# A change to a kernel

A Trainium2 kernel in raw Bass. Each change is traced through the code before it is run; then its result is given, and at the end why.

## The inputs

From the reference program:

~~~python
D_MODEL = 1024
BATCH = 1
SEQ = 512
DEPTH = 2
HEAD_DIM = 64
ROPE_THETA = 10000.0
EPS = 1e-6
N_MIXERS = 2
DIL_GROUPS = ((128, 1), (512, 4), (2048, 16))
N_DIL_GROUPS = len(DIL_GROUPS)
DIL_HEADS = D_MODEL // HEAD_DIM
DIL_WIDTH = DIL_HEADS * HEAD_DIM
DIL_IN = 3 * N_DIL_GROUPS * DIL_WIDTH + DIL_WIDTH
DIFF_HEADS = D_MODEL // HEAD_DIM // 2
DIFF_QK_DIM = HEAD_DIM
DIFF_V_DIM = 2 * HEAD_DIM
DIFF_WIDTH = DIFF_HEADS * DIFF_V_DIM
DIFF_QK_WIDTH = 2 * DIFF_HEADS * DIFF_QK_DIM
DIFF_IN = 2 * DIFF_QK_WIDTH + 2 * DIFF_WIDTH
Q_BLOCK = 128
N_DIL_LAYERS = (DEPTH + 1) // 2
N_DIFF_LAYERS = DEPTH // 2
MEM_LEN = 256
MIX_WIDTH = D_MODEL
ML_HEADS = 4
ML_WIDTH = MIX_WIDTH // 2
ML_HD = ML_WIDTH // ML_HEADS
ML_CHUNK = 64
RG_WIDTH = MIX_WIDTH - ML_WIDTH
RG_BLOCKS = 4
RG_BW = RG_WIDTH // RG_BLOCKS
RG_CONV = 4
RG_C = 8.0
IN_COLS = 4 * ML_WIDTH + 2 * ML_HEADS + 2 * RG_WIDTH
SW_HEADS = 16
SW_KV_HEADS = 4
SW_HD = D_MODEL // SW_HEADS
SW_WINDOW = 128
X_HEADS = 4
def setup_inputs(seed=0):
    out = dict(first_inputs(seed))
    for name, value in second_inputs(seed + 1).items():
        if name != "x":
            out[name + "_2"] = value
    return out
def setup_inputs(seed=0):
    import zlib
    import numpy as np
    out = dict(_drawn_inputs(seed))
    spreads = {}
    factors = {'diff_lambda_q2': 3.062,
     'diff_lambda_k2': 8.0,
     'ev_conv_b_2': 3.679,
     'ev_rg_ba_2': 8.0,
     'ev_rg_bx_2': 8.0,
     'od_sinks_2': 3.437,
     'g_mix_post_2': 4.487,
     'g_x_pre_2': 4.908,
     'g_x_post_2': 4.224,
     'g_mem_2': 3.17,
     'g_ff_pre_2': 4.633,
     'g_ff_post_2': 4.893}
    for name, (base, spread) in spreads.items():
        noise = np.random.default_rng([zlib.crc32(name.encode()), seed]).standard_normal(out[name].shape)
        drawn = base * np.exp(spread * noise) if base else spread * noise
        out[name] = __import__('jax').numpy.asarray(drawn.astype(out[name].dtype))
    for name, factor in factors.items():
        out[name] = (out[name] * factor).astype(out[name].dtype)
    return out
~~~

## The kernel

This version passes the check below. Parts that the changes do not touch are left out, as marked.

~~~python
import math
from contextlib import ExitStack
import numpy as np
import concourse.bass as bass
from concourse import mybir
F32 = mybir.dt.float32
F32R = mybir.dt.float32r
BF16 = mybir.dt.bfloat16
I32 = mybir.dt.int32
ALU = mybir.AluOpType
ACT = mybir.ActivationFunctionType
AX = mybir.AxisListType.X
S = 512
# ... lines 14 to 24 left out
D_RING, G_RING = 5, 4
# ... lines 26 to 32 left out
    at = 0
# ... lines 34 to 39 left out
NCOLS = _cols()
# ... lines 41 to 43 left out
BASE = {}
_at = 0
for _n, _c in PHASE_TILES:
    BASE[_n] = _at
    _at += _c
N_TILES = _at
N_D = BASE["dil_out"]
GAINS_POST = {"dil": 0, "diff": 1, "ev": 2, "sw": 3, "x0": 4, "x1": 5, "ff0": 6, "ff1": 7}
def build(nc, x, mem, positions, tiles, cols, post, consts, masks, maskd_in, rgw, out, upto="all"):
    ctx = ExitStack()
    with ctx:
        def sb(name, shape, dt=F32):
            return ctx.enter_context(nc.sbuf_tensor(name, shape, dt))
        def sem(name):
            return ctx.enter_context(nc.semaphore(name))
        H = sb("H", [P, TT, D])
        F = sb("F", [P, KT, S])
        uh = sb("uh", [P, KT, S], F32R)
        ul = sb("ul", [P, KT, S], F32R)
# ... lines 63 to 69 left out
        pos = sb("pos", [P, S], I32)
        colv = sb("colv", [P, NCOLS])
# ... lines 72 to 78 left out
        hid_sb = sb("hid_sb", [P, 2, 2, 4, S], F32R)
# ... lines 80 to 86 left out
        PS = ctx.enter_context(nc.psum_tensor("PS", [P, 8, 512], F32))
# ... lines 88 to 90 left out
        Tps = PS[:, TB0:TB0 + 2, :].rearrange("p b n -> p (b n)")
        loaded = [[sem(f"half_tile_loaded_{s}_{h}") for h in range(2)] for s in range(2)]
        hi_ready = sem("hi_ready")
# ... lines 94 to 100 stand in the diff
        mem_in = sem("mem_in")
        out_done = sem("out_done")
        keys_mirrored = [sem("keys_mirrored_0"), sem("keys_mirrored_1")]
# ... lines 104 to 116 left out
        xn_ready = sem("xn_ready")
        tr_ready = sem("tr_ready")
        uh_ready = sem("uh_ready")
        u_ready = sem("u_ready")
# ... lines 121 to 140 left out
        head_done = sem("head_done")
# ... lines 142 to 148 left out
        class Count:
            def __init__(self):
                self.n = {}
            def get(self, key):
                return self.n.get(key, 0)
            def add(self, key, k=1):
                self.n[key] = self.n.get(key, 0) + k
# ... lines 156 to 159 left out
        n_tiles = N_TILES if upto == "all" else BASE[upto] + dict(PHASE_TILES)[upto]
        def slot_of(n):
            return n % D_RING if n < N_D else (n - N_D) % G_RING
        def w_of(part, slot):
            if slot == G_RING:
                return w5[:, int(part is wl), :]
            return part[:, slot, :]
# ... lines 167 to 172 stand in the diff
        def draw(a): return wk(512 * (a % 2))
        def swp(a): return wk(15360 + 512 * (a % 2))
        def dq(p, g): return wk(1024 + 512 * (3 * p + g))
# ... lines 176 to 217 left out
        def sraw(a): return wk(512 * (a % 2))
# ... lines 219 to 222 left out
        def sq_(t): return wk(3072 + 512 * t)
# ... lines 224 to 247 left out
        dspare, spare = stat[:, 124:125], stat[:, 125:126]
# ... lines 249 to 259 left out
        PLAIN, MOVED, MOVED_MEM = [0, 1, 2, 3, 4, 5, 6, 7], [0, 1, 7, 2, 3, 4, 5, 6], [0, 1, 7, 2, 5, 6, 3, 4]
# ... lines 261 to 268 left out
        def early(heads):
            first = [(0, t, k) for k in range(heads) for t in range(3)] + [(0, 3, k) for k in range(heads)]
            return first + [(0, t, k) for k in range(heads, 7) for t in range(TT)]
# ... lines 272 to 288 left out
        def _(sp):
            def load(n, s, again=True):
                src = tiles[n] if isinstance(n, int) else tiles[bass.ds(n, 1)].rearrange("a p n -> (a p) n")
                for h in range(2):
                    hc = slice(512 * h, 512 * h + 512)
# ... lines 294 to 303 stand in the diff
            sp.dma_start(maskn[:, :], masks).then_inc(masks_in, 16)
            sp.dma_start(maskd[:, :], maskd_in.bitcast(BF16)).then_inc(masks_in, 16)
            sp.dma_start(pos[:, :], positions.partition_broadcast(P)).then_inc(masks_in, 16)
            sp.dma_start(rgw_sb[:, :, :], rgw).then_inc(masks_in, 16)
            def swap_halves(src, a, evac):
                sp.wait_ge(lin_evac, evac)
                for at in range(0, P, 32):
                    to = at ^ 32
                    sp.dma_start(swp(a)[to:to + 32, :], src[at:at + 32, :]).then_inc(halves_swapped[a % 2], 16)
            for n in range(2, 5):
                load(n, n % 2)
            with sp.Fori(0, HP) as i:
                for j in range(10):
                    load(i * 10 + (j + 5), (j + 5) % 2)
                    if j < 6:
                        swap_halves(draw(j), j, i * 10 + (j + 1))
            for n in range(N_D + 5, BASE["diff"] + 5):
                load(n, n % 2)
            with sp.Fori(0, HP) as i:
                for j in range(4):
                    n = i * 4 + (BASE["diff"] + j + 5)
                    load(n, (BASE["diff"] + j + 5) % 2)
                    if j < 2:
                        swap_halves(fraw(j), j, i * 4 + (LIN["diff"] + j + 1))
            def loads(first, end):
                with sp.Fori(0, (end - first) // 2) as i:
                    for s in range(2):
                        load(i * 2 + (first + s), (first + s) % 2)
                if (end - first) % 2:
                    load(end - 1, (end - 1) % 2)
# ... lines 334 to 346 stand in the diff
                loads(BASE["diff_out"] + 5, n_tiles)
# ... lines 348 to 361 stand in the diff
            def rests(first, end):
                turns = (end - first) // G_RING
                if turns:
                    with pool.Fori(0, turns) as i:
                        for j in range(G_RING):
# ... lines 367 to 378 stand in the diff
        @block.tensor
        def _(pe):
            c = Count()
            def three(out, hi_w, lo_w, hi_x, lo_x, start, stop, w_is_lhs=True):
                for m, (w, v) in enumerate(((hi_w, hi_x), (hi_w, lo_x), (lo_w, hi_x))):
                    a, b = (w, v) if w_is_lhs else (v, w)
                    last = nc.tensor.matmul(out, a, b, start=start and m == 0, stop=stop and m == 2)
                return last
            def feature_tile(n, slot, bank, lin, width=S, first_u=None, taken=lin_evac, leaves=False, at=0):
                wait(pe, taken, lin - 1)
                for k in range(KT):
# ... lines 390 to 396 stand in the diff
                    if leaves and k < KT - 1:
                        last.then_inc(rows_read, 1)
                last.then_inc(tile_used, 1)
            def norm_transposes(nt):
                for t in range(nt):
                    pe.wait_ge(xn_ready, c.add("xn"))
# ... lines 403 to 407 left out
            def half_transposes(half, banks=PLAIN):
                for t in range(2):
                    pe.wait_ge(xn_ready, c.add("xn"))
# ... lines 411 to 416 left out
            def half_tiles(n, half, u0, banks, parts=[(m, 0, KT) for m in range(4)]):
                cs = slice(256 * half, 256 * half + 256)
                for m, k0, k1 in parts:
                    slot = slot_of(n + m)
                    for k in range(k0, k1):
                        if half == 0 and k % 4 == 0:
                            pe.wait_ge(lo_ready, (n + m) * 2 + k // 4 + 1)
                        if m == 0:
                            pe.wait_ge(u_ready, u0 + max(k, 2) + 1)
                        ks = slice(k * P, (k + 1) * P)
                        last = three(PS[:, banks[m], cs], w_of(wh, slot)[:, ks], w_of(wl, slot)[:, ks],
# ... lines 428 to 430 left out
            def first_tiles(n, u0, taken=y_copied, evacuated=None, banks=PLAIN):
                half_tiles(n, 0, u0, banks, [(0, 0, KT), (1, 0, KT), (2, 0, KT), (3, 0, 4)])
                pe.wait_ge(taken, c.get("out") if evacuated is None else evacuated)
# ... lines 434 to 451 left out
            def tok_block(n, slot0, K, banks, u0=None, free=None, rows=None, t0=0):
                xh, xl = rows or (uh, ul)
                for j in range(K // 2):
                    slot = (slot0 + j) % G_RING
                    for t, b in enumerate(banks):
                        if free is not None and j == 0:
                            wait(pe, y_evac, free(t))
                        for kk in range(2):
# ... lines 460 to 462 left out
                            if u0 is not None and t == 0:
                                pe.wait_ge(u_ready, u0 + k + 1)
# ... lines 465 to 471 left out
            def last_tokens(n, piece, turn_rows, begun=0, order=FORTH):
# ... lines 473 to 482 left out
                for at, (t, j) in enumerate(((2, 0), (3, 0), (2, 1), (3, 1), (2, 2), (2, 3), (3, 2), (3, 3))):
# ... lines 484 to 487 left out
                    elif t == 3:
                        last.then_inc(tile_used, 1)
                return u0
            def begin(n, u0, pieces, banks=MOVED):
                for nb, t, k in pieces:
                    at = n + 4 * nb
                    slot, ts, ws = slot_of(at + k // 2), slice(t * P, (t + 1) * P), slice(k % 2 * 512, k % 2 * 512 + 512)
                    if nb or t in (0, 2):
                        pe.wait_ge(lo_ready, 2 * at + k + 1)
                        pe.wait_ge(u_ready, u0 + k + 1)
                    ins = three(PS[:, banks[4 * nb + t], :], w_of(wh, slot)[:, ws], w_of(wl, slot)[:, ws], uh[:, k, ts],
# ... lines 499 to 501 left out
                    elif nb == 0 and k == KT - 1:
                        ins.then_inc(bank_done, 1)
            def out_projection(name, begun=0, mem=False, free=None):
                c.add("out", 8)
                n = BASE[name]
                banks = out_banks(begun, mem)
                if not begun:
                    tok_block(n, slot_of(n), KT, [t for t in range(TT)], u0=8 * (c.add("u") - 1))
# ... lines 510 to 512 left out
                def piece(t, j):
                    slot, ts = slot_of(n + j), slice(t * P, (t + 1) * P)
                    for kk in range(2):
                        k, ws = 2 * j + kk, slice(kk * 512, kk * 512 + 512)
                        last = three(PS[:, banks[4 + t], :], w_of(wh, slot)[:, ws], w_of(wl, slot)[:, ws], uh[:, k, ts],
                                     ul[:, k, ts], k == 0, k == KT - 1, w_is_lhs=False)
                    return last
                def turn_rows():
# ... lines 521 to 527 stand in the diff
                heads = [slice(0, 64), slice(64, 128)]
                parts = [(PS[:, banks[h], lo - (n - 1) * P:2 * P],
                          dq(ap, 0)[h64, n * P:hi], dk(ap, 0)[h64, lo:hi], True, True)
                         for h, h64 in enumerate(heads)]
                parts += [(PS[32 * r:32 * r + 32, banks[h], 128 + g * P:128 + g * P + hi // 4],
                           dq(ap, g)[h64, n * P + 32 * r:n * P + 32 * r + 32], dk(ap, g)[h64, r:hi:4], True, True)
                          for g in (1, 2) for r in range(4) for h, h64 in enumerate(heads)]
# ... lines 535 to 543 left out
            def dil_pv(A, ap):
# ... lines 545 to 547 left out
                heads = [slice(0, 64), slice(64, 128)]
                for n in range(TT):
                    for h, h64 in enumerate(heads):
# ... lines 551 to 553 left out
                for n in range(1, TT):
                    for h, h64 in enumerate(heads):
# ... lines 556 to 558 left out
                for g in (1, 2):
                    for r in range(4):
                        for h, h64 in enumerate(heads):
# ... lines 562 to 566 left out
            def dil_stage(L, A, par):
                ap = 1 - par
                for j in range(10):
                    if L is not None:
                        feature_tile(L * 10 + j, j % D_RING, j % 2, L * 10 + j,
                                     first_u=u_dil if isinstance(L, int) and L == 0 and j == 0 else None,
                                     leaves=isinstance(L, int) and L == 7 and j == 9)
# ... lines 574 to 583 left out
                    if L is not None and j >= 7:
                        a = j - 1
                        pe.wait_ge(lin_evac, L * 10 + (a + 1))
# ... lines 587 to 591 left out
            def dil_last(A, par):
# ... lines 593 to 595 left out
                pe.wait_ge(lin_evac, LIN["diff"])
# ... lines 597 to 624 left out
            def diff_transposes(A, p, u):
                if u == 3 and not (isinstance(A, int) and A in (0, 7)):
                    pe.wait_ge(head_done, A)
                transposes(A * 4 + (UNIT["diff"] + u), PS[:, TB0, :],
                           [fsm(u)[:, 0, m * P:(m + 1) * P] for m in range(u + 1)])
            def diff_values(A, p, u):
                pe.wait_ge(pt_ready, A * 4 + (UNIT["diff"] + u + 1))
# ... lines 632 to 636 left out
            def diff_outputs(A):
                pe.wait_ge(y_taken, A + 9)
                if isinstance(A, int) and A == 7:
                    pe.wait_ge(head_done, A)
# ... lines 641 to 648 left out
            def diff_stage(L, A, par):
                ap = 1 - par
                former = A is not None and not (isinstance(A, int) and A == 0)
                for j in range(4):
                    if isinstance(L, int) and L == 0:
                        if j == 0:
                            first_tiles(BASE["diff"], u_diff, banks=MOVED)
                    else:
                        feature_tile(L * 4 + (BASE["diff"] + j), (slot_of(BASE["diff"]) + j) % G_RING, j % 2,
                                     L * 4 + (LIN["diff"] + j), leaves=isinstance(L, int) and L == 7 and j == 3)
# ... lines 659 to 666 left out
                    if A is not None:
                        if j == 0:
                            if isinstance(A, int) and A == 0:
                                pe.wait_ge(lin_evac, LIN["diff"] + 4)
                            pe.wait_ge(aux_taken, A * 3 + (AUX["diff"] + 2))
                        diff_scores(A, ap, j)
                    if j == 3:
                        pe.wait_ge(lin_evac, L * 4 + (LIN["diff"] + 3))
# ... lines 675 to 677 left out
                    if former and j == 3:
                        pe.wait_ge(pt_ready, A * 4 + (UNIT["diff"] + 3))
                        diff_outputs(A - 1)
            def diff_last():
                n, u0 = BASE["diff_out"], 8 * (c.add("u") - 1)
                pe.wait_ge(lin_evac, LIN["ev"])
# ... lines 684 to 686 left out
                pe.wait_ge(aux_taken, AUX["ev"])
# ... lines 688 to 702 left out
                pe.wait_ge(max_ready, 7 * 4 + (UNIT["diff"] + 4))
# ... lines 704 to 724 left out
            def attend(name, units, between=None, tiles=None):
# ... lines 726 to 732 left out
                def unit_scores(n):
                    if "tile" in units[n]:
                        pe.wait_ge(lin_evac, units[n]["tile"])
# ... lines 736 to 762 left out
            if on("ev"):
# ... lines 764 to 768 left out
                        feature_tile(b + m, slot_of(b + m), m % 2, LIN["ev"] + m, leaves=m == 24)
# ... lines 770 to 776 left out
                def ml_scores(k):
                    h, n = k // 4, k % 4
                    pe.wait_ge(lin_evac, LIN["ev"] + 11 + 4 * h)
# ... lines 780 to 783 left out
                def ml_values(k):
                    h, n = k // 4, k % 4
                    pe.wait_ge(pt_ready, U + k + 1)
                    if n == 0:
                        pe.wait_ge(y_taken, 16 + h)
                        pe.wait_ge(aux_taken, AUX["ev"] + h + 1)
                    chain(PS[:, 6, n * P:(n + 1) * P], [(ev_(h)[:, m, :], ept(k)[:, m * P:(m + 1) * P])
                                                        for m in range(n + 1)]).then_inc(pv_done, 1)
                for m in range(25):
# ... lines 793 to 808 left out
                    if m >= 12 and m % 4 == 0:
                        h = m // 4 - 3
                        pe.wait_ge(lin_evac, LIN["ev"] + m)
                        wait(pe, aux_taken, AUX["ev"] + h)
# ... lines 813 to 823 left out
                n, u_out = BASE["ev_out"], 8 * (c.add("u") - 1)
                pe.wait_ge(lin_evac, LIN["ev"] + 25)
                begin(n, u_out, EV_EARLY[0:2], MOVED_MEM)
                pe.wait_ge(aux_taken, AUX["ev"] + 4)
# ... lines 828 to 841 left out
            if on("ev_out"):
                u_mem = out_projection("ev_out", 6, mem=True)
            def cross(l, u0):
                name = f"x{l}"
                b, L0 = BASE[name], LIN[name]
                for m in range(8):
                    feature_tile(b + m, slot_of(b + m), m % 2, L0 + m, width=MEM, at=MEM,
                                 first_u=u0 if m == 0 else None)
                pe.wait_ge(y_copied, c.get("out"))
                for nb in range(2):
                    n = b + 8 + 4 * nb
                    tok_block(n, slot_of(n), KT, [2 + 2 * nb, 3 + 2 * nb], t0=2)
                    if nb == 0:
                        pe.wait_ge(lin_evac, L0 + 8)
# ... lines 856 to 864 left out
                def tiles(at):
                    for m in ((4, 5), (6,), (7,))[at]:
                        feature_tile(n + m, slot_of(n + m), m % 2, L0 + 8 + m)
                    if at == 0:
                        pe.wait_ge(lin_evac, L0 + 8 + 4)
# ... lines 870 to 880 left out
            def mlp(l, u0):
                name = f"ff{l}"
                b, s0 = BASE[name], slot_of(BASE[name])
# ... lines 884 to 898 left out
                def down_last(par):
                    n = b + 60
                    pe.wait_ge(hid_ready, f0 + 32)
                    def piece(t, at):
                        if t == 1 and at == 0:
                            pe.wait_ge(y_evac, y0 + 56)
                        slot, ts = slot_of(n + at), slice(t * P, (t + 1) * P)
# ... lines 906 to 934 left out
            if on("sw"):
                b = BASE["sw"]
                first_tiles(b, u_sw, taken=y_evac, evacuated=FF_Y0[0] + 64)
                for m in (4, 5):
                    feature_tile(b + m, slot_of(b + m), m % 2, LIN["sw"] + m)
                    a = m - 2
                    pe.wait_ge(lin_evac, LIN["sw"] + a + 1)
# ... lines 942 to 945 left out
                def quarter(n):
                    m, q = 6 + n // 4, n % 4
                    slot = slot_of(b + m)
                    if q % 2 == 0:
                        pe.wait_ge(lo_ready, 2 * (b + m) + q // 2 + 1)
                    if q == 0 and m > 6:
                        pe.wait_ge(lin_evac, LIN["sw"] + m)
# ... lines 953 to 978 left out
                def between(n):
                    if n < 22:
                        quarter(n + 2)
                        if n == -1:
                            pe.wait_ge(lin_evac, LIN["sw"] + 6)
                        return
                    if n == 22:
                        pe.wait_ge(lin_evac, LIN["sw"] + 12)
# ... lines 987 to 993 left out
        def _(act):
            c = Count()
            def split(n, slot, raw_slot, loads, ring, used=None):
                wait(act, tile_used, n + (1 - ring) if used is None else used)
                for h in range(2):
                    hc = slice(512 * h, 512 * h + 512)
                    act.wait_ge(loaded[raw_slot][h], loads * 16)
                    nc.scalar.activation(w_of(wh, slot)[:, hc], raw[:, raw_slot, hc], ACT.Copy).then_inc(hi_ready, 1)
# ... lines 1002 to 1014 left out
            def norm_squares(src, nt, first=False, waits=True):
                for t in range(nt) if isinstance(nt, int) else nt:
                    if first:
                        act.wait_ge(x_in[t], 16)
                    elif src is H and waits:
# ... lines 1020 to 1028 left out
            def half_hi(gain, half, banks=PLAIN):
                for k in range(KT):
                    if k % 4 < 2:
                        act.wait_ge(tr_ready, c.add("tr"))
                    else:
                        act.wait_ge(u_ready, c.get("u") + k - 1)
# ... lines 1035 to 1037 left out
            def split_input(k0, k1):
                for k in range(k0, k1):
                    nc.scalar.activation(uh[:, k, :], F[:, k, :], ACT.Copy).then_inc(uh_ready, 1)
            def split_read_rows(k0, k1):
                for k in range(k0, k1):
                    act.wait_ge(rows_read, c.get("rows") + k + 1)
# ... lines 1044 to 1083 left out
            def out_projection(name, gain, mem_of=None, begun=0, again=False, rows=2):
# ... lines 1085 to 1098 left out
                for t in range(TT):
                    if t < 3:
                        act.wait_ge(bank_done, c.add("bank"))
# ... lines 1102 to 1106 left out
                def square(t):
                    if t == (3 if mem_of is None else MEM_FORTH[3]):
                        act.wait_ge(tile_used, b + 8)
                    else:
                        act.wait_ge(bank_done, c.add("bank"))
# ... lines 1112 to 1125 left out
            def pt(U, dst, src):
                act.wait_ge(pt_psum, U + 1)
                wait(act, pv_done, U - 1)
                nc.scalar.activation(dst, src, ACT.Copy).then_inc(pt_ready, 1)
            def gate_tile(n, dst, dexp, bank, used_gate, scale=1.0):
                act.wait_ge(tile_used, n + 1)
                wait(act, gate_ready, used_gate)
                nc.scalar.activation(dst, PS[:, bank, :], ACT.Copy, scale=scale)
                nc.scalar.activation(dexp, PS[:, bank, :], ACT.Tanh, scale=0.5)
                nc.scalar.drain().then_inc(lin_evac, 1)
            def take(n, dst, bank, bias=None, width=S):
                act.wait_ge(tile_used, n + 1)
                if bias is None:
# ... lines 1139 to 1145 stand in the diff
            norm_hi(("norm_pre", 0), TT)
            split(2, 2, 0, 2, D_RING)
            def setup():
# ... lines 1149 to 1161 left out
            def dil_stage(L, A, par):
                for j in range(10):
# ... lines 1164 to 1173 left out
                    elif j < 9:
# ... lines 1175 to 1215 left out
                exps(A * 4 + (UNIT["diff"] + u),
                     [(fsm(u)[:, m, 0:(u + 1) * P], negmax(u)[:, m:m + 1],
                       den(u)[:, 1:2] if m else fden(p)[:, u:u + 1]) for m in range(2)])
            def diff_pt(A, u):
                pt(A * 4 + (UNIT["diff"] + u), fpt(u)[:, 0:(u + 1) * P], PS[:, TB0, 0:(u + 1) * P])
            def diff_stage(L, A, par):
                ap = 1 - par
                former = A is not None and not (isinstance(A, int) and A == 0)
                for j in range(4):
# ... lines 1225 to 1228 left out
                    n = L * 4 + (BASE["diff"] + j)
                    first = isinstance(L, int) and L == 0
                    if not (first and j == 0):
                        split(n + 3, (slot_of(BASE["diff"]) + j + 3) % G_RING, (j + 3) % 2,
                              L * 2 + (BASE["diff"] // 2 + (j + 3) // 2 + 1), G_RING)
                    if isinstance(L, int) and L == 7 and j == 3:
                        act.wait_ge(head_done, 5)
                        split_read_rows(0, 2)
                    bank = MOVED[j] if first else j % 2
                    if j < 2:
                        act.wait_ge(aux_taken, L * 3 + (AUX["diff"] - 2 + j))
                        take(n, fraw(j), bank)
                    elif j == 2:
                        act.wait_ge(aux_ready, L + READY["diff"])
                        take(n, fvt, bank)
                    else:
                        gate_tile(n, fgraw, fgexp, bank, L + 8)
# ... lines 1246 to 1249 left out
                    if former and j == 1:
                        diff_squares(A - 1, par)
# ... lines 1252 to 1257 stand in the diff
                if last:
                    nc.scalar.activation(hroot, stat[:, 0:4], ACT.Sqrt, scale=1.0 / P, bias=col("eps"))
                    nc.scalar.activation(hnms, stat[:, 0:4], ACT.Identity, scale=-0.5 / P, bias=col("neps"))
                nc.scalar.drain().then_inc(head_sq, 1)
            def diff_last():
                b = BASE["diff_out"]
                diff_exps(6, 0, 3)
                split_input(2, 3)
                diff_exps(7, 1, 0)
                diff_pt(6, 3)
                split_input(3, 4)
# ... lines 1269 to 1272 left out
                split_input(4, 5)
                diff_exps(7, 1, 2)
                diff_pt(7, 1)
                act.wait_ge(head_done, 6)
                split_input(5, 6)
                diff_exps(7, 1, 3)
                diff_pt(7, 2)
                split_g(b + 4)
                nc.scalar.activation(spare, spare, ACT.Sqrt)
# ... lines 1282 to 1289 stand in the diff
            if on("diff"):
                diff_stage(0, None, 0)
# ... lines 1292 to 1301 left out
            if on("ev"):
                b = BASE["ev"]
                def ev_tile(m):
# ... lines 1305 to 1308 left out
                    elif m == 4:
                        take(b + m, gif, m % 2, bias=col("b_if"))
                    elif m < 9:
                        take(b + m, F[:, m - 1, :], m % 2)
                    elif m % 4 == 1:
                        take(b + m, eq(m // 4 - 2), m % 2)
                    elif m % 4 == 2:
                        take(b + m, ek(m // 4 - 2), m % 2)
                    elif m % 4 == 3:
                        wait(act, aux_ready, READY["ev"] + m // 4 - 2)
                        act.wait_ge(tile_used, b + m + 1)
                        nc.scalar.activation(evt, PS[:, m % 2, :], ACT.Copy, scale=0.5).then_inc(lin_evac, 1)
                    else:
                        act.wait_ge(tile_used, b + m + 1)
                        nc.scalar.activation(F[:, m // 4 - 3, :], PS[:, m % 2, :], ACT.Tanh, scale=0.5)\
                            .then_inc(lin_evac, 1)
                def ml_exps(k):
                    h, n = k // 4, k % 4
                    wait(act, pt_psum, UNIT["ev"] + k - 2)
# ... lines 1328 to 1335 left out
                def head_hi(p0, p1):
                    for p in range(p0, p1):
                        act.wait_ge(rows_read, c.get("rows") + min(p + 1, KT - 1))
# ... lines 1339 to 1404 left out
            def cross(l):
# ... lines 1406 to 1412 left out
                for t in range(TT):
                    norm_squares(H, [t], waits=False)
# ... lines 1415 to 1490 left out
            if on("sw"):
# ... lines 1492 to 1498 left out
                def ex(k):
                    w = P if k % 4 == 0 else 2 * P
                    act.wait_ge(max_ready, UNIT["sw"] + k + 1)
# ... lines 1502 to 1507 left out
                def split_heads(k):
                    heads = {20: (0, 1), 21: (1, 3), 22: (3, 4), 23: (4, 5), 26: (5, 6), 30: (6, 7)}.get(k)
                    if heads is None:
                        return
                    act.wait_ge(y_taken, Y0["sw"] + heads[1])
                    for h in range(*heads):
                        act.wait_ge(rows_read, c.get("rows") + h + 1)
# ... lines 1515 to 1539 left out
        def _(dve):
# ... lines 1541 to 1567 left out
            def norm_row(src, t, n_rms, at=0):
                dve.wait_ge(rms_ready, n_rms)
                inverse(inv[:, t:t + 1], rms[:, t:t + 1], nms[:, t:t + 1], cor[:, t:t + 1])
                v.tensor_scalar(xn[:, at + t, :], src[:, t, :], inv[:, t:t + 1], None, ALU.mult).then_inc(xn_ready, 1)
# ... lines 1572 to 1574 left out
            def norm_lo(gain, nt=TT):
                for k in range(KT):
                    dve.wait_ge(uh_ready, c.add("uh"))
                    v.scalar_tensor_tensor(ul[:, k, 0:nt * P], PS[:, k, 0:nt * P], col(gain[0], gain[1] + k),
                                           uh[:, k, 0:nt * P].bitcast(F32), ALU.mult, ALU.subtract)\
                        .then_inc(u_ready, 1)
            def half_lo(gain, half, banks=PLAIN):
                for k in range(KT):
                    dve.wait_ge(uh_ready, c.add("uh"))
                    cs = slice(256 * half, 256 * half + 256)
                    v.scalar_tensor_tensor(ul[:, k, cs], half_ps(half, k, banks), col(gain[0], gain[1] + k),
                                           uh[:, k, cs].bitcast(F32), ALU.mult, ALU.subtract).then_inc(u_ready, 1)
# ... lines 1587 to 1632 left out
            def split_lo(k0, k1):
                for k in range(k0, k1):
                    dve.wait_ge(uh_ready, c.add("uh"))
                    v.tensor_tensor(ul[:, k, :], F[:, k, :], uh[:, k, :].bitcast(F32), ALU.subtract)\
                        .then_inc(u_ready, 1)
            def bring(t, n_rms, again=False):
# ... lines 1639 to 1641 left out
                one = slice(t, t + 1)
                inverse(yinv[:, one], yrms[:, one], ynms[:, one], ycor[:, one])
                v.scalar_tensor_tensor(H[:, t, :], Y[:, t, :], yinv[:, one], H[:, t, :], ALU.mult, ALU.add)\
                    .then_inc(h_tile, 1)
            def out_projection(gain, mem_of=None, again=False, begun=False, rows=2):
                banks = out_banks(begun, mem_of is not None)
                if not begun:
                    split_lo(rows, KT)
# ... lines 1650 to 1652 left out
                c.add("bank", 6)
                def scaled(t, nb=1):
                    dve.wait_ge(y_squared, c.add("ysq"))
                    cols = slice(nb * 512, nb * 512 + 512)
                    v.tensor_tensor(Y[:, t, cols], PS[:, banks[4 * nb + t], :], gB[:, cols], ALU.mult)\
# ... lines 1658 to 1668 left out
                for sm, ps, mask, scale, out, start in parts:
                    v.tensor_tensor_reduce(sm, ps, mask, -scale, start, ALU.add, ALU.min, out)
                v.drain().then_inc(max_ready, 1)
# ... lines 1672 to 1684 stand in the diff
                def plain(x):
                    return x.rearrange("p (n i r) -> p n i r", n=TT, r=4) if by_residue else x
                dve.wait_ge(lin_evac, n_lin)
# ... lines 1688 to 1691 left out
                v.tensor_tensor(placed(dst), plain(swp(a)), plain(sinT), ALU.mult)
                step()
                v.tensor_tensor(dst, tmp, dst, ALU.subtract)
                v.drain().then_inc(aux_taken, 1)
            def silu(dst, g, e, n):
# ... lines 1697 to 1703 stand in the diff
            step()
            v.tensor_tensor(tmp16[:, 0:4], tmp16[:, 4:8], col("lam", 0, 4), ALU.max)
            v.tensor_scalar(hba, col("ba", 0, 4), 0.5, None, ALU.mult)
# ... lines 1707 to 1712 left out
            def setup():
# ... lines 1714 to 1718 left out
                v.tensor_scalar(nc8, tmp16[:, 0:4], 8.0, None, ALU.mult)
                v.tensor_scalar(neglam, neglam, -LAMBDA_INIT, None, ALU.add)
# ... lines 1721 to 1726 stand in the diff
                         by_residue=a % 2 == 0)
                else:
                    dve.wait_ge(aux_ready, L * 3 + (a - 5))
                    v.tensor_copy(dv(par, a - 6).rearrange("p t n -> p (t n)"), PS[:, XB, :]).then_inc(aux_taken, 1)
            def dil_result(A, ap):
                dve.wait_ge(pv_done, A * 4 + 4)
                dst = F[:, A, :] if isinstance(A, int) else \
                    F[:, bass.ds(A, 1), :].rearrange("p a n -> p (a n)")
                v.tensor_tensor(dst.rearrange("p (n i r) -> p n r i", n=TT, r=4),
# ... lines 1736 to 1814 left out
            def diff_result(A, p):
                dve.wait_ge(head_tr, A + 1)
                dst = F[:, A, :] if isinstance(A, int) else \
                    F[:, bass.ds(A, 1), :].rearrange("p a n -> p (a n)")
                v.scalar_tensor_tensor(dst, PS[:, TB0, :], subcol, fgate(p), ALU.mult, ALU.mult)
                v.drain().then_inc(head_done, 1)
# ... lines 1821 to 1825 left out
            def diff_weights(A, p, u):
                w = (u + 1) * P
                dve.wait_ge(exp_ready, A * 4 + (UNIT["diff"] + u + 1))
# ... lines 1829 to 1909 left out
            if on("ev"):
# ... lines 1911 to 1916 left out
                def conv(q):
                    dve.wait_ge(lin_evac, L0 + q + 1)
# ... lines 1919 to 1925 left out
                def gelu(q):
                    dve.wait_ge(lin_evac, L0 + 6 + q)
# ... lines 1928 to 1953 left out
                def ml_rows():
                    dve.wait_ge(lin_evac, L0 + 5)
# ... lines 1956 to 1998 left out
                def ml_values_in(h):
                    dve.wait_ge(aux_ready, READY["ev"] + h + 1)
                    v.tensor_copy(ev_(h).rearrange("p t n -> p (t n)"), PS[:, 7, :]).then_inc(aux_taken, 1)
                def ml_result(h):
                    dve.wait_ge(pv_done, UNIT["ev"] + 4 * h + 4)
                    v.scalar_tensor_tensor(F[:, h, :], F[:, h, :], 1.0, PS[:, 6, :], ALU.add, ALU.mult)
                    v.drain().then_inc(y_taken, 1)
                def head_lo(p0, p1):
                    for p in range(p0, p1):
                        dve.wait_ge(uh_ready, c.add("uh"))
                        v.tensor_tensor(ul[:, p, :], F[:, EV_HEADS[p], :], uh[:, p, :].bitcast(F32), ALU.subtract)\
                            .then_inc(u_ready, 1)
# ... lines 2011 to 2078 left out
            def cross(l):
# ... lines 2080 to 2082 left out
                for nb in range(2):
                    for t in range(2):
                        if t == 0:
                            dve.wait_ge(bank_done, c.add("bank"))
# ... lines 2087 to 2096 left out
                def mx(k):
                    mask_max(UNIT[name] + k, [(xsm(k), PS[:, SB0 + k % 2, 0:MEM], maskn[:, 0:MEM], 1.0 / 16,
                                               negmax(k)[:, 0:1], BIG)], buffers=3)
                def result(k):
                    h, n = k // TT, k % TT
                    dve.wait_ge(pv_done, UNIT[name] + k + 1)
# ... lines 2103 to 2105 left out
                for k in range(16):
                    if k < 15:
                        mx(k + 1)
                    dve.wait_ge(exp_ready, UNIT[name] + k + 1)
# ... lines 2110 to 2122 left out
            def mlp(l):
# ... lines 2124 to 2172 left out
                else:
                    at = c.get("rms")
# ... lines 2175 to 2178 left out
                c.add("bank", 45)
# ... lines 2180 to 2183 left out
            if on("sw"):
                dve.wait_ge(act_step, 5)
                for a in range(5):
# ... lines 2187 to 2190 left out
                    else:
                        sw_cos(a)
                        sw_turn(skp(a) if a < 2 else sq_(a - 4), a)
                def mx(k):
                    w = P if k % 4 == 0 else 2 * P
                    s0 = 2 * (k // 4)
                    mask_max(UNIT["sw"] + k, [(ssm(k)[:, m, 0:w], PS[:, sw_bank(k) + m, 0:w], maskn[:, 768 - w:768],
                                               0.125, negmax(k)[:, m:m + 1], nsink[:, s0 + m:s0 + m + 1])
                                              for m in range(2)], buffers=3)
                def result(t):
# ... lines 2201 to 2208 stand in the diff
                    w = P if k % 4 == 0 else 2 * P
                    dve.wait_ge(exp_ready, UNIT["sw"] + k + 1)
                    v.tensor_tensor(rdn(k), den(k), sinkx(k), ALU.add)
                    step()
                    v.reciprocal(rdn(k), rdn(k))
                    step()
# ... lines 2215 to 2227 stand in the diff
                v.drain()
                split_lo(7, KT)
# ... lines 2230 to 2235 left out
def tile_list():
    out = []
    def feat(w, at, dup=None):
# ... lines 2239 to 2241 left out
    def toks(w, rows=range(4)):
        for nb in range(2):
            for j in rows:
# ... lines 2245 to 2299 left out
def lay_out(a):
# ... lines 2301 to 2314 left out
    cols = np.zeros((P, NCOLS), np.float32)
# ... lines 2316 to 2356 left out
    at = 4 * (p % 32) + p // 32
# ... lines 2358 to 2377 left out
~~~

## The check

Each version is built for the chip and then run in the instruction-level simulator with its race detector on. The run must end, and the outputs must be finite and agree with the reference within bounds. A version can fail by a data race, a semaphore race, a deadlock, NaN or inf, wrong values, a read of memory that it has not written, or a refusal by the build. The simulator fills memory that was never written with NaN and refuses most reads of bytes that still belong to an earlier tile.

## Change 1, to the kernel above

~~~diff
--- before.py
+++ after.py
@@ -94,7 +94,9 @@
         lo_ready = sem("lo_ready")
         tile_used = sem("tile_used")
         lin_evac = sem("lin_evac")
+        cols_in = sem("cols_in")
         consts_in = sem("consts_in")
+        root_table = sem("root_table")
         masks_in = sem("masks_in")
         x_in = [sem(f"x_in_{t}") for t in range(TT)]
         gain_in = sem("gain_in")
@@ -167,6 +169,7 @@
         UNIT = {"dil": 0, "diff": 32, "ev": 64, "x0": 80, "sw": 96, "x1": 128}
         AUX = {"dil": 0, "diff": 72, "ev": 96, "sw": 100}
         READY = {"dil": 0, "diff": 24, "ev": 32, "sw": 36}
+        ROWS = {"diff": 4, "ev": 8, "sw": 22}
         LIN = {"dil": 0, "diff": 80, "ev": 112, "x0": 137, "sw": 153, "x1": 165}
         def wk(at, n=512):
             return work[:, at:at + n]
@@ -294,10 +297,10 @@
                     if again:
                         sp.wait_ge(lo_ready, n * 2 + (h - 3))
                     sp.dma_start(raw[:, s, hc], src[:, hc]).then_inc(loaded[s][h], 16)
-            sp.dma_start(colv[:, :], cols).then_inc(consts_in, 16)
+            sp.dma_start(colv[:, :], cols).then_inc(cols_in, 16)
             for t in range(TT):
                 sp.dma_start(H[:, t, :], x[t * P:(t + 1) * P, :]).then_inc(x_in[t], 16)
-                if t == 0:
+                if t == 1:
                     sp.dma_start(cst[:, :], consts).then_inc(consts_in, 16)
             for s in range(2):
                 load(s, s, again=False)
@@ -334,13 +337,15 @@
             if on("sw"):
                 loads(BASE["diff_out"] + 5, BASE["sw"] + 5)
                 for m in range(12):
+                    if m >= 6:
+                        swap_halves(sraw(m), m, LIN["sw"] + m + 1)
                     load(BASE["sw"] + m + 5, (BASE["sw"] + m + 5) % 2)
                     if m in (2, 3):
                         sp.wait_ge(aux_taken, AUX["sw"] + m - 1)
                         for at in (0, 64):
                             sp.dma_start(skm(m - 2)[64 - at:128 - at, :], skp(m - 2)[at:at + 64, :])\
                                 .then_inc(keys_mirrored[m - 2], 16)
-                    else:
+                    elif m < 6:
                         swap_halves(sraw(m), m, LIN["sw"] + m + 1)
                 loads(BASE["sw"] + 17, n_tiles)
             else:
@@ -348,14 +353,17 @@
             sp.wait_ge(out_done, 16 * TT)
         @block.gpsimd
         def _(pool):
-            def rest(n, slot, s, weights=None):
+            def rest(n, slot, s, weights=None, rows=None):
                 for h in range(2):
                     hc = slice(512 * h, 512 * h + 512)
                     pool.wait_ge(hi_ready, n * 2 + (h + 1))
                     if weights is not None and h == 0:
                         pool.wait_ge(probs_ready, weights)
+                    if rows is not None and h == 0:
+                        pool.wait_ge(xn_ready, rows)
                     nc.gpsimd.tensor_tensor(w_of(wl, slot)[:, hc], raw[:, s, hc], w_of(wh, slot)[:, hc].bitcast(F32),
                                             ALU.subtract).then_inc(lo_ready, 1)
+            pool.wait_ge(xn_ready, 4)
             with pool.Fori(0, N_D // D_TILES) as i:
                 for j in range(D_TILES):
                     rest(i * D_TILES + j, j % D_RING, j % 2)
@@ -367,12 +375,22 @@
                             rest(i * G_RING + (first + j), slot_of(first + j), (first + j) % 2)
                 for n in range(first + turns * G_RING, end):
                     rest(n, slot_of(n), n % 2)
+            def one(n, **waits):
+                rest(n, slot_of(n), n % 2, **waits)
             if on("sw"):
+                rests(N_D, BASE["diff"])
+                one(BASE["diff"], rows=ROWS["diff"] + 2)
+                rests(BASE["diff"] + 1, BASE["ev"])
+                one(BASE["ev"], rows=ROWS["ev"] + 2)
+                rests(BASE["ev"] + 1, BASE["ev"] + 15)
+                for m in range(15, 25):
+                    one(BASE["ev"] + m, weights=UNIT["ev"] + m - 14)
+                rests(BASE["ev_out"], BASE["sw"])
+                one(BASE["sw"], rows=ROWS["sw"] + 2)
                 in_units = BASE["sw"] + 9
-                rests(N_D, in_units)
+                rests(BASE["sw"] + 1, in_units)
                 for t in range(7):
-                    n = in_units + t
-                    rest(n, slot_of(n), n % 2, weights=UNIT["sw"] + 4 * t + 4)
+                    one(in_units + t, weights=UNIT["sw"] + 4 * t + 4)
                 rests(in_units + 7, n_tiles)
             else:
                 rests(N_D, n_tiles)
@@ -390,7 +408,7 @@
                     if k % 4 == 0:
                         pe.wait_ge(lo_ready, n * 2 + (k // 4 + 1))
                     if first_u is not None:
-                        pe.wait_ge(u_ready, first_u + max(k, 2) + 1)
+                        pe.wait_ge(u_ready, first_u + k + 1)
                     ks = slice(k * P, (k + 1) * P)
                     last = three(PS[:, bank, 0:width], w_of(wh, slot)[:, ks], w_of(wl, slot)[:, ks],
                                  uh[:, k, at:at + width], ul[:, k, at:at + width], k == 0, k == KT - 1)
@@ -521,7 +539,7 @@
                     pe.wait_ge(y_copied, c.get("out") - 4)
                     return half_transposes(1, mem_banks(banks)) if mem else half_transposes(0, banks)
                 return last_tokens(n, piece, turn_rows, begun, MEM_FORTH if mem else FORTH)
-            pe.wait_ge(consts_in, 32)
+            pe.wait_ge(consts_in, 16)
             u_dil = norm_transposes(TT)
             def dil_scores(A, ap, n, banks=(SB0, SB1), ahead=1):
                 lo, hi = max(n - 1, 0) * P, (n + 1) * P
@@ -1139,7 +1157,9 @@
                     nc.scalar.activation(dst, PS[:, bank, 0:width], ACT.Copy).then_inc(lin_evac, 1)
                 else:
                     nc.scalar.activation(dst, PS[:, bank, 0:width], ACT.Identity, bias=bias).then_inc(lin_evac, 1)
-            act.wait_ge(consts_in, 32)
+            act.wait_ge(root_table, 1)
+            nc.scalar.activation(spare, spare, ACT.Sqrt)
+            act.wait_ge(cols_in, 16)
             norm_squares(H, TT, first=True)
             for n in range(2):
                 split(n, n, n % 2, n // 2 + 1, D_RING)
@@ -1252,6 +1272,9 @@
             def diff_squares(A, p, last=False):
                 act.wait_ge(pv_done, A * 4 + (UNIT["diff"] + 4))
                 for t in range(TT):
+                    if last and t == 2:
+                        act.wait_ge(head_done, 7)
+                        split_input(6, 7)
                     nc.scalar.activation(fsq, PS[:, fo_bank(p), t * P:(t + 1) * P], ACT.Square, scale=frden(p)[:, t:t + 1],
                                          accum_out=stat[:, t:t + 1])
                     nc.scalar.drain()
@@ -1282,8 +1305,6 @@
                 diff_pt(7, 3)
                 split_g(b + 5)
                 diff_squares(7, 1, last=True)
-                act.wait_ge(head_done, 7)
-                split_input(6, 7)
                 split_g(b + 6)
                 act.wait_ge(head_done, 8)
                 split_input(7, KT)
@@ -1672,13 +1693,17 @@
             def sw_cos(m):
                 dve.wait_ge(lin_evac, LIN["sw"] + m + 1)
                 v.tensor_tensor(stmp, sraw(m), scos, ALU.mult)
-            def sw_turn(dst, m):
+            def sw_sin(dst, m):
                 n_swap = 32 + m // 2 + 1 - (m > 3)
                 dve.wait_ge(halves_swapped[m % 2], n_swap * 64)
                 v.tensor_tensor(dst, swp(m), ssin, ALU.mult)
                 step()
+            def sw_turned(dst):
                 v.tensor_tensor(dst, stmp, dst, ALU.subtract)
                 v.drain().then_inc(aux_taken, 1)
+            def sw_turn(dst, m):
+                sw_sin(dst, m)
+                sw_turned(dst)
             def turn(dst, src, a, n_lin, n_swap, tmp, by_residue=False, between=None):
                 def placed(x):
                     return x.rearrange("p (n r i) -> p n i r", n=TT, r=4) if by_residue else x
@@ -1697,7 +1722,8 @@
                 dve.wait_ge(lin_evac, n)
                 v.scalar_tensor_tensor(dst, e, 1.0, g, ALU.add, ALU.mult)
                 v.drain().then_inc(gate_ready, 1)
-            dve.wait_ge(consts_in, 32)
+            v.memset(spare, 1.0).then_inc(root_table, 1)
+            dve.wait_ge(cols_in, 16)
             v.tensor_tensor(lqk[:, 0:1], col("lq", 0), col("lq", 1), ALU.mult)
             v.tensor_tensor(lqk[:, 1:2], col("lq", 2), col("lq", 3), ALU.mult)
             v.tensor_scalar(tmp16[:, 4:8], col("lam", 0, 4), -1.0, None, ALU.mult)
@@ -1721,6 +1747,7 @@
                 step()
             norm_rows(H)
             norm_lo(("norm_pre", 0))
+            dve.wait_ge(consts_in, 16)
             def dil_consume(L, a, par):
                 if a < 6:
                     turn((dk if a % 2 else dq)(par, a // 2), draw(a), a, L * 10 + (a + 1), L * 3 + (a // 2 + 1), dtmp,
@@ -2201,8 +2228,8 @@
                     dve.wait_ge(pv_done, UNIT["sw"] + 4 * t + 4)
                     v.tensor_copy(F[:, t, :], PS[:, OB, :]).then_inc(y_taken, 1)
                 sw_cos(5)
+                mx(0)
                 sw_turn(sq_(1), 5)
-                mx(0)
                 for k in range(32):
                     if k < 31:
                         mx(k + 1)
@@ -2215,13 +2242,15 @@
                     for m in range(2):
                         v.tensor_scalar(ssm(k)[:, m, 0:w], ssm(k)[:, m, 0:w], rdn(k)[:, m:m + 1], None, ALU.mult)
                     v.drain().then_inc(probs_ready, 1)
+                    if k % 4 == 2 and k <= 22:
+                        sw_cos(6 + k // 4)
+                    if k % 4 == 3 and k <= 23:
+                        sw_sin(sq_(2 + k // 4), 6 + k // 4)
                     if k % 4 == 0 and 4 <= k <= 24:
-                        sw_cos(5 + k // 4)
+                        sw_turned(sq_(1 + k // 4))
                     if k >= 4 and k % 4 == 1:
                         result(k // 4 - 1)
-                    if k % 4 == 1 and 5 <= k <= 25:
-                        sw_turn(sq_(1 + k // 4), 5 + k // 4)
-                    heads = {21: (0, 1), 22: (1, 2), 23: (2, 3), 26: (3, 4), 27: (4, 5), 28: (5, 6), 30: (6, 7)}.get(k)
+                    heads = {21: (0, 1), 22: (1, 2), 23: (2, 3), 26: (3, 4), 27: (4, 5), 28: (5, 6), 31: (6, 7)}.get(k)
                     if heads is not None:
                         split_lo(*heads)
                 result(7)
~~~

### Trace

1. Hunks in order.
 - New semaphores `cols_in`, `root_table`; new dict `ROWS`.
 - SP: `colv` now signals `cols_in`; `cst` is loaded after H row 1.
 - SP, sw: for m >= 6 the half swap goes before the load of tile m+5.
 - Pool: `rest` may wait on `xn_ready`; a leading `xn_ready >= 4`; tile ranges are cut into pieces, with `probs_ready` waits on ev tiles 15..24.
 - PE: `feature_tile` waits `first_u + k + 1` instead of `first_u + max(k, 2) + 1`; `consts_in` 32 becomes 16.
 - ACT: waits `root_table`, runs Sqrt on `spare`, then waits `cols_in`.
 - ACT: `split_input(6, 7)` moves inside `diff_squares(last)`.
 - DVE: `sw_turn` is split into `sw_sin` and `sw_turned`; memset of `spare`; later `consts_in` wait; `mx(0)` moves up; the sw loop places turns earlier and head 6's split at k=31.

2. Constants. `colv` alone raises `cols_in` to 16 and `cst` alone raises `consts_in` to 16, so each wait is met by one full DMA. PE waits for `cst` before its first transposes. DVE reads `col("lq")`, `col("lam")` after `cols_in`, and reaches `consts_in` before `dil_consume`. Whether `setup()` on either engine reads `cst` is in left-out lines. No printed line does.

3. `spare`. `v.memset(spare, 1.0).then_inc(root_table, 1)` precedes ACT's `act.wait_ge(root_table, 1)`, so Sqrt reads written bytes. `spare` is `stat[:, 125:126]`, a 4-byte column, legal for both engines. An older initialisation of `spare` by DVE, if placed later in left-out lines, could collide with this Sqrt; it cannot be seen.

4. SP order for sw. m=6: the swap waits `lin_evac >= LIN + 7`, that is tile 6 evacuated; tiles through sw+10 are already loaded. Does tile 6 need tile 11? `quarter(0..3)` waits only `lo_ready` of sw+6, loaded at m=1. m=11: the swap needs tile 11, loaded at m=6. m=0,1,4,5 still swap after the load, m=2,3 mirror keys. No cycle through these lines.

5. DVE turns. k=2: `sw_cos(6)`; k=3: `sw_sin(sq_(2), 6)`; k=4: `sw_turned(sq_(2))`. k=10, 11, 12: tile 8 into `sq_(4)`. k=22, 23, 24: tile 11 into `sq_(7)`. Each `stmp` is consumed before the next `sw_cos` writes it, and `step()` follows the sine. `n_swap` for m=6 is 32+3+1-1 = 35, unchanged. Can `sw_cos(6)` at k=2 starve ACT? `mx(3)` has been issued by then, and PE's `quarter(4)`, called at `between(2)`, already waits `lin_evac` LIN+7. ACT's position of that take is left out. With `mx(0)` ahead of the turn of tile 5, the waits of unit 0's scores are left out as well; unit 0 takes `sq_(0)`, not `sq_(1)`.

6. Head 6's split at k=31 follows `result(6)` at k=29, and ACT's `split_heads(30)` needs only `y_taken` Y0+7. Later is harmless unless PE blocks on `u_ready` before scores(31); that order is not printed.

7. Pool counts. `ROWS`: the first norm gives 4 rows, diff 8, ev 12, then x0 (4) with mem (2) and ff0 (4) reach 22 for sw. That matches the dict. ev tile 15 waits 65, unit 0; unit 0's scores need `LIN + 11`, tiles 0..10. Tile 24 waits 74, unit 9, head 2, whose scores need LIN+19, tiles 0..18. No tile waits on itself. Pieces join: N_D..diff, diff, diff+1..ev, ev, ev+1..ev+14, ev+15..24, ev_out..sw, sw, sw+1..sw+8, then seven. `slot_of` and n % 2 keep the same values as before.

8. `diff_squares(7, last)`: at t=2, ACT waits `head_done` 7, the result of head 6, which does not need head 7's squares. Row 6 is still split before row 7, so the order of `uh_ready` holds.

9. The u wait. Where is `first_u` used in printed code? In `dil_stage` and in `cross`. Dil: `norm_lo` reads `PS[:, k, 0:nt * P]`, one whole bank per k. Tile 0 writes bank 0; at k=0 `u_ready >= u_dil + 1` says DVE has finished bank 0, and `uh_ready` says the same of ACT. Bank 1 belongs to tile 1, after all eight. The new wait is enough here.

10. Cross: `u_mem = out_projection("ev_out", 6, mem=True)`, whose `turn_rows` returns `half_transposes(1, mem_banks(banks))`. This is the half layout: eight k of 256 fp32 columns are 2048 columns, four banks, two k in each. Which pairs share? `half_hi` for k % 4 < 2 waits `tr_ready`, otherwise `u_ready` at `c.get("u") + k - 1`: ACT may read k=2 only after DVE has finished k=0, and k=3 after k=1. That is how one keeps ACT and DVE off one bank, so k and k+2 share a bank. `half_tiles` agrees with `max(k, 2)` when it writes `banks[0]`.

11. Which banks hold the mem half? The turn waits `y_copied` at `c.get("out") - 4`, so only the first four output banks are known to be free; in `MOVED_MEM` these are 0, 1, 7, 2. The other four hold the second column block, still in progress. `mem_banks` is left out, but the transposes can only sit in those four, each full. Bank 0 is then among them. The passing wait of 3 at k=0 fits the pair (0, 2) there; a pair (4, 6) would not have been covered.

12. Cross m=0: `feature_tile(..., 0, ..., width=MEM, at=MEM, first_u=u0)` writes `PS[:, 0, 0:256]`. Old: at k=0 the wait was u0+3, so k=0 and k=2 were read. New: u0+1. PE may start its first matmul into bank 0 while ACT reads k=2 (it is released by the same `u_ready` u0+1) and DVE's `half_lo` of k=2 is still to come. Does another wait order them? `wait(pe, taken, lin - 1)` concerns earlier evacuations, and `lo_ready` concerns weights. The `y_copied` wait in `cross` comes after the eight tiles. Nothing printed orders PE's write after the k=2 reads.

13. Consequence: the Trainium skill's PSUM page states that a TensorE write and a ScalarE or VectorE read in one bank and quadrant at once is a collision, even at disjoint columns. If the columns coincide, k=2 of the memory is also overwritten before it is split.

14. Weighing. The constants, turns, swaps and Pool gates close on printed lines, apart from orders left out. The shortened u wait is sufficient for dil, yet in `cross` it drops the only order between PE's write to bank 0 and the reads of k=2 there. The inference rests on the unseen `mem_banks`, but the bank count leaves it little room. The forecast is a data race on a PSUM bank at the first tile of x0; a hang through unseen orders is second.

Verdict before the run: it fails with a data race (chance of passing: 24 in 100).

### Result

The version failed with a data race.

~~~text
PsumBankConflict: PSUM bank conflict (core 0): PE WRITE(PS) and the earlier Activation READ(PS) both use PSUM bank 0, partitions 0-31, and nothing orders them: the earlier instruction is Activation instruction #954 and engine PE is only synchronized with Activation instructions through #952.
Prior Instruction I-15299 : ACT Activation wait:S[u_ready]>=65 out=[dt.float32r@uh_set+1280:[[4096, 128], [1, 256]]] in=[dt.float32@PS_set+256:[[4096, 128], [1, 256]], 0, dt.float32@colv_set+50:[[136, 128], [1, 1]], 0] func=ActivationFunctionType.Identity  update:S[uh_ready]++1
Current Instruction I-7243 :  PE Matmult wait:S[u_ready]>=65 out=[dt.float32@PS_set:[[4096, 128], [1, 256]]] in=[dt.float32r@uh_set+256:[[4096, 128], [1, 256]], dt.float32r@wh_set+1024:[[4096, 128], [1, 128]]] start_tensor_calc=True stop_tensor_calc=False tile_size=(128, 128) tile_position=(0, 0) 
~~~

## Trying a fix

Step 12 found this. The message's bank 0 read at `PS_set+256`, written to `uh_set+1280`, is ACT's k=2; PE's k=0 matmul reads `uh_set+256`. Both wait for 65, u0+1. The half layout needs u0+3 there; `dil_stage` does not.

~~~diff
--- before.py
+++ after.py
@@ -403,5 +403,5 @@
                     last = nc.tensor.matmul(out, a, b, start=start and m == 0, stop=stop and m == 2)
                 return last
-            def feature_tile(n, slot, bank, lin, width=S, first_u=None, taken=lin_evac, leaves=False, at=0):
+            def feature_tile(n, slot, bank, lin, width=S, first_u=None, taken=lin_evac, leaves=False, at=0, least_k=2):
                 wait(pe, taken, lin - 1)
                 for k in range(KT):
@@ -409,5 +409,5 @@
                         pe.wait_ge(lo_ready, n * 2 + (k // 4 + 1))
                     if first_u is not None:
-                        pe.wait_ge(u_ready, first_u + k + 1)
+                        pe.wait_ge(u_ready, first_u + max(k, least_k) + 1)
                     ks = slice(k * P, (k + 1) * P)
                     last = three(PS[:, bank, 0:width], w_of(wh, slot)[:, ks], w_of(wl, slot)[:, ks],
@@ -588,5 +588,5 @@
                     if L is not None:
                         feature_tile(L * 10 + j, j % D_RING, j % 2, L * 10 + j,
-                                     first_u=u_dil if isinstance(L, int) and L == 0 and j == 0 else None,
+                                     first_u=u_dil if isinstance(L, int) and L == 0 and j == 0 else None, least_k=0,
                                      leaves=isinstance(L, int) and L == 7 and j == 9)
                     if isinstance(L, int) and L == 0 and j == 2:
~~~

With `least_k=2`, the tile in `cross` waits for u0+3 before it writes bank 0, so ACT's and DVE's reads of k=2 are over. `dil_stage` keeps the change's shorter wait, where bank 0 holds only k=0. No count changes, and the wait for three is the one that passed before. What remains is a second fault hidden behind the first, in the later sw turns or Pool gates; their printed counts close, so passing is likely. Chance of passing: 85 in 100.

The patched version passed the check.

The run confirms that the order before the first tile's write to bank 0 in `cross` was the fault; no second one shows in the simulator, and the patched version was not run on a chip. It cures the race. It gives up only the earlier start in `cross` and in any left-out caller that passes `first_u`; `dil_stage` keeps its shorter wait. `half_tiles` still has `max(k, 2)`, so it needs no mending.

## Why change 1 failed

The rule is on the PSUM page of the Trainium skill: a TensorE write and a ScalarE or VectorE read of one bank and quadrant must be ordered, even at disjoint columns. In the kernel before the change, `max(k, 2)` held PE until DVE's `half_lo` had finished k=2, and that waits for ACT's `uh_ready`, so both readers were done. On a chip an overlap would raise `PSUM_COLLISION` and give the reader wrong data.

The trace in hindsight. The forecast was right, and by the true cause. Steps 10 to 12 decided it. Step 11 inferred the banks from the left-out `mem_banks`; the message confirms that k=2 lies in bank 0. That k=0 shares the bank still rests on the waits of `half_hi`.

Step 6 is false in "needs only `y_taken` Y0+7": for heads (6, 7) ACT also waits for `rows_read` at `c.get("rows") + 7`.

Step 13's "If the columns coincide" is settled: they do not, being 256 to 511 for the read against 0 to 255 for the write.

Steps 2 to 6 left doubts on unseen lines (`setup()`, `spare`, ACT's take of tile 6, PE's order). The patched version passes with those changes in place, so none of them fails in the simulator; no run tested one alone.

To carry over. When a wait in a shared helper is loosened, check every caller's PSUM layout: where two k slices share a bank, the writer must wait for the last reader of that bank in the quadrants it writes, not only for its own slice.
